# A change to a kernel

A Trainium2 kernel in Tile. Each change is traced through the code before it is run; then its result is given, and at the end why.

## The inputs

From the reference program:

~~~python
D_MODEL = 1024
BATCH = 1
SEQ = 1024
DEPTH = 2
HEAD_DIM = 64
A_Q_HEADS = 4
A_KV_HEADS = 2
A_RADIUS = 128
B_WIDTH = 256
SHORT_CONV = 3
C_HEADS = 4
C_Q_RANK = 256
C_KV_RANK = 128
C_NOPE_DIM = 64
C_ROPE_DIM = 32
C_V_DIM = 64
C_Q_BLOCK = 128
ROPE_THETA = 10000.0
D_HEADS = 4
D_PATTERNS = ((128, 1), (512, 4), (2048, 16))
REL_BUCKETS = 32
REL_MAX_DISTANCE = 1024
N_BIAS_HEADS = A_Q_HEADS + D_HEADS * len(D_PATTERNS)
MIX_WIDTH = A_Q_HEADS * HEAD_DIM + B_WIDTH + C_HEADS * C_V_DIM + D_HEADS * HEAD_DIM
IN_SPLITS = (A_Q_HEADS * HEAD_DIM, A_KV_HEADS * HEAD_DIM, A_KV_HEADS * HEAD_DIM,
             B_WIDTH, B_WIDTH, B_WIDTH,
             C_Q_RANK, C_KV_RANK, C_ROPE_DIM) + (D_HEADS * HEAD_DIM,) * (3 * len(D_PATTERNS))
IN_WIDTH = sum(IN_SPLITS)
D_FF = ((8 * D_MODEL // 3 + 127) // 128) * 128
FFN_CONV = 3
EPS = 1e-6
NEG = -1e30
kernel_name = 'hybrid_parallel_mixer_encoder'
_drawn_inputs = setup_inputs
def setup_inputs(seed: int = 0) -> dict:
    key = jax.random.key(seed)
    ks = jax.random.split(key, 18)
    f32 = jnp.float32
    def nrm(k, shape, scale):
        return jax.random.normal(k, shape, f32) * scale
    L = DEPTH
    return {
        'x': nrm(ks[0], (BATCH, SEQ, D_MODEL), 1.0),
        'c': nrm(ks[1], (BATCH, D_MODEL), 1.0),
        'positions': jnp.tile(jnp.arange(SEQ, dtype=jnp.int32)[None, :], (BATCH, 1)),
        'rel_bias': nrm(ks[2], (REL_BUCKETS, N_BIAS_HEADS), 0.5),
        'w_mod': nrm(ks[3], (L, D_MODEL, 6 * D_MODEL), 0.5 * D_MODEL ** -0.5),
        'b_mod': nrm(ks[4], (L, 6 * D_MODEL), 0.01),
        'norm_g': 1.0 + nrm(ks[5], (L, 4, D_MODEL), 0.1),
        'w_in': nrm(ks[6], (L, D_MODEL, IN_WIDTH), D_MODEL ** -0.5),
        'a_sink': nrm(ks[7], (L, A_Q_HEADS), 0.5),
        'b_conv': nrm(ks[8], (L, SHORT_CONV, B_WIDTH), SHORT_CONV ** -0.5),
        'c_norm_q': 1.0 + nrm(ks[9], (L, C_Q_RANK), 0.1),
        'c_norm_kv': 1.0 + nrm(ks[10], (L, C_KV_RANK), 0.1),
        'c_w_uq': nrm(ks[11], (L, C_Q_RANK, C_HEADS * (C_NOPE_DIM + C_ROPE_DIM)), C_Q_RANK ** -0.5),
        'c_w_ukv': nrm(ks[12], (L, C_KV_RANK, C_HEADS * (C_NOPE_DIM + C_V_DIM)), C_KV_RANK ** -0.5),
        'w_out': nrm(ks[13], (L, MIX_WIDTH, D_MODEL), MIX_WIDTH ** -0.5),
        'w_up': nrm(ks[14], (L, D_MODEL, 2 * D_FF), D_MODEL ** -0.5),
        'ffn_conv': nrm(ks[15], (L, FFN_CONV, 2 * D_FF), FFN_CONV ** -0.5),
        'w_down': nrm(ks[16], (L, D_FF, D_MODEL), D_FF ** -0.5),
    }
def setup_inputs(seed=0):
    import zlib
    import numpy as np
    out = dict(_drawn_inputs(seed))
    spreads = {}
    factors = {'a_sink': 200.0, 'c_norm_q': 8.0, 'c_norm_kv': 4.906, 'rel_bias': 4.291}
    for name, (base, spread) in spreads.items():
        noise = np.random.default_rng([zlib.crc32(name.encode()), seed]).standard_normal(out[name].shape)
        drawn = base * np.exp(spread * noise) if base else spread * noise
        out[name] = __import__('jax').numpy.asarray(drawn.astype(out[name].dtype))
    for name, factor in factors.items():
        out[name] = (out[name] * factor).astype(out[name].dtype)
    return out
~~~

## The kernel

This version passes the check below. Parts that the changes do not touch are left out, as marked.

~~~python
import math
from contextlib import ExitStack
from itertools import cycle
import numpy as np
import concourse.bass as bass
import concourse.tile as tile
from concourse import mybir
F32 = mybir.dt.float32
F32R = mybir.dt.float32r
I32 = mybir.dt.int32
AF = mybir.ActivationFunctionType
ALU = mybir.AluOpType
AX = mybir.AxisListType
PSUM = bass.MemoryType.PSUM
DRAM = bass.MemoryType.DRAM
DEPTH = 2
D = 1024
S = 1024
KT = 8
DFF = 2816
FT = DFF // 128
# ... lines 22 to 30 left out
PW = _o
# ... lines 32 to 49 left out
HALVES = (slice(0, 512), slice(512, 1024))
# ... lines 51 to 62 left out
    for off, ln, zero, st, rad, step in zip(OH_OFF, OH_LEN, OH_ZERO, OH_STRIDE, OH_RADIUS, OH_STEP):
# ... lines 64 to 67 left out
class Trunk:
    def __init__(self, ctx, tc, a):
        self.ctx, self.tc, self.nc, self.a = ctx, tc, tc.nc, a
        self.last = self.be = None
    def pool(self, name, bufs=1, **kw):
        return self.ctx.enter_context(self.tc.tile_pool(name=name, bufs=bufs, **kw))
    def tmp(self, tag):
        return self.t4.tile([128, 1026], F32, name=f"t{tag}", tag=f"t{tag}")[:, :1024]
# ... lines 76 to 80 left out
    def weight(self, src, n=1024, pool=None, tags=("wh", "wl"), eng=None, to=None):
        nc = self.nc
        raw = self.raw.tile([128, 1024], F32, name="raw", tag="raw")
# ... lines 84 to 129 left out
        for eng, acc in accs.items():
# ... lines 131 to 149 left out
    def temps(self, pool=None, tag="", x=None, more=False):
        if pool:
            bufs = {"acc": 1, "sq": 2, "t": 2 if x == "few" else 3, "x": 2}
            if more:
                bufs = {"acc": 3, "sq": 8, "t": 3, "x": 4}
            return lambda kind: pool.tile([128, 1024 if kind == "x" else 512], F32, name=kind, tag=kind + tag,
                                          bufs=bufs[kind])
        tags = {"acc": cycle("a"), "sq": cycle("bc"), "t": cycle("nbc")}
        def get(kind):
            if kind == "x":
                return x() if x else self.raw.tile([128, 1024], F32, name="raw", tag="raw")
            return self.tmp(next(tags[kind]))[:, :512]
        return get
    def setup(self):
        nc, a = self.nc, self.a
        c = self.const
        self.par = c.tile([128, PW], F32, name="par")
# ... lines 167 to 176 left out
    def open_u(self, name):
        self.uctx = ExitStack()
        self.ub = self.uctx.enter_context(self.tc.tile_pool(name=name, bufs=1, reuse_waits="tile", side="right"))
    def open_end(self):
        self.be = self.pool("be", reuse_waits="tile", side="right")
        return self.be
    def open_h(self, name):
        self.hctx = ExitStack()
        p = self.hctx.enter_context(self.tc.tile_pool(name=name, bufs=1, reuse_waits="tile", side="right"))
# ... lines 186 to 188 left out
    def open_shared(self, name):
        self.hctx = ExitStack()
        p = self.hctx.enter_context(self.tc.tile_pool(name=name, bufs=1, reuse_waits="tile", side="right"))
# ... lines 192 to 198 left out
        def mixed():
# ... lines 200 to 202 left out
        self.mixed = mixed
        return qlc, kls, rt, sc
    def tables(self):
        nc, a, tc = self.nc, self.a, self.tc
        with tc.tile_pool(name="tab", bufs=1, reuse_waits="tile") as p:
# ... lines 208 to 223 left out
    def rotary(self):
        nc, a, tc = self.nc, self.a, self.tc
        with tc.tile_pool(name="rot", bufs=1, reuse_waits="tile") as p:
# ... lines 227 to 238 left out
            def nearest(dst, src, scale):
                nc.vector.tensor_scalar(dst, src, scale, magic, op0=ALU.mult, op1=ALU.add)
                nc.vector.tensor_scalar(dst, dst, magic, None, op0=ALU.subtract)
            def fma(dst, x, s, y):
                nc.vector.scalar_tensor_tensor(dst, x, s, y, op0=ALU.mult, op1=ALU.add)
# ... lines 244 to 264 left out
            nc.vector.tensor_scalar(t, hi, -1.0, None, op0=ALU.mult)
            nc.vector.tensor_tensor(t, t, hi, op=ALU.max)
            nc.vector.tensor_scalar(t, t, -1.0, math.pi / 2, op0=ALU.mult, op1=ALU.add)
# ... lines 268 to 271 left out
            nc.vector.tensor_scalar(tbl[:, :, 32:48], tbl[:, :, 48:64], -1.0, None, op0=ALU.mult)
            nc.vector.tensor_copy(self.csk[:, :, 0:16], tbl[:, :, 0:16])
            nc.vector.tensor_copy(self.csk[:, :, 16:32], tbl[:, :, 48:64])
            for i in range(2):
                ps = self.psc.tile([128, 512], F32, name="pm", tag="psc")
                for j in range(4):
                    nc.tensor.transpose(ps[0:64, 128 * j:128 * j + 128], tbl[:, 4 * i + j, :], self.ident)
# ... lines 279 to 285 stand in the diff
            acc = room[u] if room else self.mc.tile([128, 512], F32, name="mc", tag="mc")
            for k in range(KT):
# ... lines 288 to 307 stand in the diff
        acc = mc.tile([128, n], F32, name="mc", tag="mc")
        row = mc.tile([1, 512 - n], F32, name="row", tag="row")
        ps = self.pj.tile([128, 512], F32, name="pj", tag="pj")[0:1, :512 - n]
        for k in range(KT):
            w = mr.tile([128, 512], F32, name="mr", tag="mr")
            at = 1024 * j + 512 * c
            nc.sync.dma_start(w, self.a["w_mod"][l, 128 * k:128 * k + 128, at:at + 512])
            s = self.cact[:, k:k + 1]
            if k == 0:
                nc.vector.tensor_scalar(acc, w[:, :n], s, None, op0=ALU.mult)
            else:
                nc.vector.scalar_tensor_tensor(acc, w[:, :n], s, acc, op0=ALU.mult, op1=ALU.add)
            nc.tensor.matmul(ps, s, w[:, n:], start=k == 0, stop=k == KT - 1)
        nc.scalar.activation(row, ps, AF.Copy)
        return l, j, [acc, row], 4 * c
    def mod_end(self, part):
        nc = self.nc
        l, j, accs, at = part
        ps = self.psc.tile([128, 512], F32, name="pm", tag="psc")
        blocks = [acc[:, at:at + 128] for acc in accs for at in range(0, acc.shape[1], 128)]
        for t, block in enumerate(blocks):
            nc.tensor.matmul(ps[:, t:t + 1], block, self.ones[0:block.shape[0], 0:1], start=True, stop=True)
        self.mod_put(l, j, at, len(blocks), ps)
    def mod_fold(self, part, t):
        nc = self.nc
        l, j, accs, _ = part
        r, s, m = (self.small() for _ in range(3))
        for u, acc in enumerate(accs):
            nc.vector.transpose(t, acc)
            nc.vector.tensor_reduce(r[:, 16 * u:16 * u + 16], t.rearrange("p (f i) -> p f i", i=32), axis=AX.X,
                                    op=ALU.add)
        nc.vector.tensor_copy(s[0:64], r[64:128])
        nc.vector.tensor_add(r[0:64], r[0:64], s[0:64])
        nc.vector.tensor_copy(s[0:32], r[32:64])
        nc.vector.tensor_add(r[0:32], r[0:32], s[0:32])
        for b in range(4):
            nc.vector.tensor_copy(m[32 * b:32 * b + 32, 0:8], r[0:32].rearrange("p (t b) -> p b t", b=4)[:, b])
        self.mod_put(l, j, 0, 8, m)
    def mod_put(self, l, j, at, n, m):
        nc = self.nc
        o = l * 48 + j * 8 + at
        nc.vector.tensor_add(self.mod[:, o:o + n], m[:, 0:n], self.par[:, _P["bmod"] + o:_P["bmod"] + o + n])
        g = {1: 0, 2: 1, 4: 2, 5: 3}.get(j)
        if g is not None:
            g = l * 32 + g * 8 + at
# ... lines 353 to 375 left out
    def dense_input(self, y, l, half, temp, adders):
# ... lines 377 to 389 left out
        self.t2, self.t3, self.t4w = [], [], []
        for i in range(4):
            j = 4 + i
            a, b, t12 = y[i], y[j], temp("x")
            t1, t2, t3, t4 = t12[:, n1], t12[:, n2], temp("sq"), temp("t")
# ... lines 395 to 403 left out
            for to, k, t, eng in ((self.t2, i, t2, None), (self.t4w, None, t4, nc.vector), (self.t3, j, t3, None)):
                room = self.te.tile([128, 1024], F32R, name="t4", tag=f"t4{i}") if k is None else self.new_y(k, F32R)
                self.split(room[:, n1], room[:, n2], t, eng)
                to.append((room[:, n1], room[:, n2]))
    def residual(self, y, l, g, hs, xsrc, dst, temp, adders=None, rs=None):
        nc, w = self.nc, hs.stop - hs.start
        rs = rs or self.rstd([t[:, hs] for t in y], D, temp, adders)
        for k in range(KT):
            yk = y[k][:, hs]
            if k % 2 == 0:
                xs = temp("x")[:, :2 * w]
# ... lines 415 to 422 left out
        nc.tensor.matmul(ps, wh, xh, start=first, stop=False, skip_group_check=True)
        nc.tensor.matmul(ps, wh, xl, start=False, stop=False, skip_group_check=True)
        return nc.tensor.matmul(ps, wl, xh, start=False, stop=last, skip_group_check=True)
# ... lines 426 to 438 left out
            ps = self.pj.tile([128, 512], F32, name="pj", tag="pj")
# ... lines 440 to 446 left out
        ks = [self.kp.tile([128, S], F32R, name="ks", tag="ks") for _ in range(2)]
        for half, ps in self.project(l, name, i):
# ... lines 449 to 462 left out
        for half, ps in self.project(l, name, i):
# ... lines 464 to 473 left out
    def new_v(self, tag, heads, pool=None, ones=True):
# ... lines 475 to 479 left out
        def taken(tt, h):
            at = 65 * (heads * tt + h)
            return v[:, at:at + 96]
        def put(t0, t1):
            return v[:, 65 * heads * t0:65 * heads * t1].rearrange("p (t h c) -> p t h c", h=heads, c=65)[..., 0:64]
        taken.tile = v
# ... lines 486 to 491 left out
        for half, ps in self.project(l, "av", 0):
# ... lines 493 to 500 left out
    def values(self, l, p):
# ... lines 502 to 507 left out
        room = [self.sp.tile([128, 1024], F32R, name=t, tag=t) for t in ("s20", "s21")]
        ws = [self.weight(src[:, k * w:min(k + n, KT) * w], min(n, KT - k) * w, to=room if k == n else None)
# ... lines 510 to 544 left out
    def scores(self, ps, ks, kt, q, q0, q1, first=True):
# ... lines 546 to 550 left out
        self.last = nc.tensor.matmul(ps, ks[:, c], ql[:, q0:q1], start=False, stop=True, skip_group_check=True)
    def weigh(self, o, v, h, pieces, s, n, scale=1.0, seen=None):
        nc = self.nc
        seen = set() if seen is None else seen
        for at in range(0, n, 512):
            w = min(512, n - at)
            nc.scalar.activation(s[:, at:at + w], s[:, at:at + w], AF.Exp, scale=scale)
            for tt, off, cs, co in pieces:
                if at <= off < at + w:
                    nc.tensor.matmul(o[0:96, co], v(tt, h), s[:, cs], start=co.start // 512 not in seen, stop=False,
                                     skip_group_check=True)
# ... lines 562 to 577 left out
        self.mark = nc.vector.tensor_mul(out(dst), nat(src), out(t[b:b + 64, :q]))
# ... lines 579 to 590 left out
    def half_a(self, l, h, half, ks, q, v, bias, o, es):
        nc = self.nc
        base = 512 * half
        s = self.sp.tile([128, 2048], F32, name="s", tag=next(self.turn))
        pieces, cover = [], {0: [], 1: [], 2: []}
# ... lines 596 to 601 left out
            ps = self.psc.tile([128, 512], F32, name="psc", tag="psc")
# ... lines 603 to 608 left out
        for slot, c in cover.items():
            at = 0
            for x0, x1 in sorted(c) + [(512, 512)]:
                if x0 > at:
                    nc.vector.memset(s[:, 512 * slot + at:512 * slot + x0], NEG)
                at = x1
# ... lines 615 to 636 left out
        ks = self.heads_k(l, "ak", 0, between=lambda: next(va))
# ... lines 638 to 649 left out
    def scores_d(self, p, h, ks, q):
# ... lines 651 to 653 left out
        pieces = []
        def put(off, ps, n, bc0, reps=1):
# ... lines 656 to 668 left out
                ps = self.psc.tile([128, 512], F32, name="psc", tag="psc")
# ... lines 670 to 676 left out
        elif p == 1:
            for kt in range(2):
                for i in range(0, 4, 2):
                    ps = self.psc.tile([128, 512], F32, name="psc", tag="psc")
                    for u in range(2):
# ... lines 682 to 684 left out
                        at, c0 = 1024 * kt + 256 * r, 512 * (r % 2) + r // 2
                        pieces.append((2 * r + kt, at, slice(at, at + 256), slice(c0, c0 + 511, 2)))
                    put(1024 * kt + 256 * i, ps, 512, 128 - 128 * kt, 2)
        else:
            for i in range(0, 8, 4):
                ps = self.psc.tile([128, 512], F32, name="psc", tag="psc")
                for u in range(4):
# ... lines 692 to 694 left out
                    pieces.append((j, 128 * j, slice(128 * j, 128 * j + 128), slice(c0, c0 + 509, 4)))
                put(128 * i, ps, 512, 0, 4)
        return s, pieces
    def attend_d(self, h, units, vs):
# ... lines 699 to 701 left out
        slots = [(r, s[:, at:at + 1024]) for r, (s, _) in zip(DILATION, units) for at in range(0, s.shape[1], 1024)]
# ... lines 703 to 717 left out
        for p, (s, pieces) in enumerate(units):
            self.weigh(o, vs[p], h, pieces, s, s.shape[1], seen=seen)
        den = self.denominators(o, 1024, nat, v3)
        self.store_mix(768 + 64 * h, self.normalise(None, o[0:64], 1024, 0, den, nat, v3))
    def modulations(self):
# ... lines 723 to 729 stand in the diff
        def pattern(p, i):
            ks = self.heads_k(l, f"dk{p}", i, DILATION[p])
            qs = self.heads_q(l, f"dq{p}", i, DILATION[p])
            return [self.scores_d(p, 2 * i + j, ks[j], qs[j]) for j in range(2)]
        vs, units = [], []
        for p in range(3):
            next(fill, None)
# ... lines 737 to 739 left out
        next(fill, None)
# ... lines 741 to 745 left out
    def product_b(self, l, i, t, o, halves=(0, 1)):
# ... lines 747 to 749 left out
        for half, ps in self.project(l, "bc", i, halves):
            nc.scalar.activation(t[:, 1 + 512 * half:513 + 512 * half], ps, AF.Copy)
        for half, ps in self.project(l, "bh", i, halves):
            hs = slice(1 + 512 * half, 513 + 512 * half)
            if i == 0:
                nc.scalar.activation(o[:, hs], ps, AF.Copy)
# ... lines 756 to 758 left out
    def finish_b(self, l, i, t, o):
        nc = self.nc
        o = o[:, :1024]
        self.conv3(o, t, lambda t: self.par[:, _P["bconv"] + l * 6 + t * 2 + i:_P["bconv"] + l * 6 + t * 2 + i + 1])
        for half, ps in self.project(l, "bb", i):
            hs = HALVES[half]
            if l == i == 0:
                nc.scalar.activation(t[:, hs], ps, AF.Copy)
                nc.gpsimd.tensor_mul(o[:, hs], o[:, hs], t[:, hs])
# ... lines 768 to 777 stand in the diff
        nc = self.nc
        out = {}
        for name, n, g in (("ckv", 1, _P["cnkv"] + l), ("cq", 2, _P["cnq"] + 2 * l)):
            hi = [self.lp.tile([128, S], F32R, name=f"{name}h{i}") for i in range(n)]
            lo = [self.lp.tile([128, S], F32R, name=f"{name}l{i}") for i in range(n)]
            raw = [(self.qp.tile([128, S], F32, name="raw", tag="qh") if n == 1 else
                    (self.lp if i else self.kp).tile([128, S], F32, name="raw", tag="ks")) for i in range(n)]
            for i in range(n):
                for half, ps in self.project(l, name, i):
                    nc.scalar.activation(raw[i][:, 512 * half:512 * half + 512], ps, AF.Copy)
            tags = {"acc": cycle("a"), "sq": cycle("b"), "t": cycle("n")}
            rs = self.rstd(raw, 128 * n, lambda kind: self.tmp(next(tags[kind])))
            for i in range(n):
                nc.vector.scalar_tensor_tensor(raw[i], raw[i], self.par[:, g + i:g + i + 1], rs,
                                               op0=ALU.mult, op1=ALU.mult)
                self.split(hi[i], lo[i], raw[i])
# ... lines 794 to 808 left out
    def key_rows(self, kt):
        nc = self.nc
        krh, krl = (self.lp.tile([128, S], F32R, name=n) for n in ("krh", "krl"))
        for i in range(2):
            ps = self.psc.tile([128, 512], F32, name="pm", tag="psc")
            for j in range(4):
                nc.tensor.transpose(ps[0:64, 128 * j:128 * j + 128], kt[:, 4 * i + j, :], self.ident)
            hs = slice(512 * i, 512 * i + 512)
            nc.scalar.activation(krh[64:128, hs], ps[0:64, :], AF.Copy)
# ... lines 818 to 826 left out
            ps = self.pj.tile([128, 512], F32, name="pj", tag="pj")
# ... lines 828 to 832 left out
    def group_c(self, l, lat, kr, v, wuk, wuq):
# ... lines 834 to 858 left out
                ps = self.pj.tile([128, 512], F32, name="pj", tag="pj")
# ... lines 860 to 866 left out
        ks, qs = keys(0), queries(0)
        end = lambda o, dst=None: self.normalise(dst, o[0:64], 1024, 64 if dst is not None else 0,
                                                 self.denominators(o, 1024))
        last = None
        for h in range(4):
# ... lines 872 to 881 left out
            last = o
# ... lines 883 to 888 left out
    def attend_c(self, l, h, quarter, kh, kl, qh, ql, v, o):
# ... lines 890 to 893 left out
        pieces = []
        for i in range(4):
            pool, tag = (self.pj, "pj") if i > 1 and h == 3 else (self.psc, "psc")
            ps = pool.tile([128, 512], F32, name="psc", tag=tag)
            for u in range(2):
                kt = 2 * i + u
                ts = slice(128 * kt, 128 * kt + 128)
                with self.behind():
                    self.last = self.mm3(ps[:, 256 * u:256 * u + 256], kh[:, ts], kl[:, ts], qh[:, qs],
                                         ql[:, qs], u == 0, True)
                pieces.append((kt, 256 * kt, slice(256 * kt, 256 * kt + 256), qs))
            nc.scalar.activation(s[:, 512 * i:512 * i + 512], ps, AF.Copy)
# ... lines 906 to 913 left out
        for eng, c0, c1 in ((nc.vector, 0, 4), (nc.gpsimd, 7, 8), (nc.vector, 4, 7)):
            s3 = s[:, 256 * c0:256 * c1].rearrange("p (s q) -> p s q", q=256)
            eng.tensor_sub(s3, s3, m.unsqueeze(1).broadcast_to([128, c1 - c0, 256]))
        self.weigh(o, v, h, pieces, s, 2048, 96.0 ** -0.5)
    def mixer(self, l):
        tc, nc = self.tc, self.nc
        with ExitStack() as e:
            def p(n, b, ctx=e, **kw):
                return ctx.enter_context(tc.tile_pool(name=f"{n}{l}", bufs=b, reuse_waits="tile", **kw))
            self.cp = p("cp", 1)
            self.vp, self.kp, self.qp = p("vp", 1), p("kp", 3), p("qp", 2)
            with ExitStack() as e2:
                self.qlp, self.bp, self.sp = p("qlp", 1, e2), p("bp", 1, e2), p("sp", 1, e2)
                self.vst = p("vst", 2, e2)
                self.ql = [self.qlp.tile([128, S], F32R, name=f"ql{h}") for h in range(2)]
                for h in range(2):
                    nc.gpsimd.memset(self.ql[h][64 - 64 * h:128 - 64 * h].bitcast(F32), 0.0)
                self.turn = cycle(("s00", "s01", "s10"))
# ... lines 932 to 935 left out
            tb, ob = (self.kp.tile([128, 1026], F32, name="u", tag="ks") for _ in range(2))
# ... lines 937 to 941 left out
            self.cs = self.lp.tile([128, S], F32, name="cs")
            nc.vector.memset(self.cs[0:64, :], 1.0)
            nc.sync.dma_start(self.cs[64:128, :], self.csd)
            self.finish_b(l, 1, tb, ob)
            kr = self.key_rows(self.key_rope())
# ... lines 947 to 952 stand in the diff
            self.group_c(l, lat, kr, v, wuk, wuq)
    def project_out(self, l, y, between):
        nc = self.nc
        order = ORDER_MIX
        with self.tc.tile_pool(name=f"wo{l}", bufs=1, reuse_waits="tile") as wo:
            def load(m, eng=None):
                at = (None, ("wh", "wl")) if m < 2 else (self.fw, ("uh", "ul")) if m < 5 else (wo, (f"oh{m}", f"ol{m}"))
                return self.weight(self.a["w_out"][l, m], 1024, *at, eng=eng)
            ws = [load(m) for m in range(2)]
# ... lines 962 to 964 left out
            for half in range(2):
                hs = HALVES[half]
# ... lines 967 to 969 left out
            ws += [load(m, nc.vector) for m in range(2, 4)]
            def products(half, ms, pools, turns):
                hs = HALVES[half]
                ps = [pool.tile([128, 512], F32, name="pw", tag=tag) for pool, tag in pools]
                for i, k in sorted(((i, k) for i in range(len(ms)) for k in order),
                                   key=lambda t: order.index(t[1]) if turns else t[0]):
                    w, ks = ws[ms[i]], slice(128 * k, 128 * k + 128)
                    self.mm3(ps[i], w[0][:, ks], w[1][:, ks], self.hh[k][:, hs], self.hl[k][:, hs],
                             k == order[0], k == order[-1])
                    if k == order[-1]:
                        nc.scalar.activation(y[ms[i]][:, hs], ps[i], AF.Copy)
            pj, psc = (self.pj, "pj"), (self.psc, "psc")
            products(0, range(4), (pj, pj, psc, psc), True)
            ws += [load(m) for m in range(4, 8)]
            for m in range(4, 8):
                products(0, (m,), (pj,), False)
            between[0]()
            for m in (2, 3, 4, 5, 0, 1, 6, 7):
                products(1, (m,), (pj,), False)
                if m == 0:
                    between[1]()
    def pair(self, dt=F32R):
        pool, tags = ((self.fw, ("uh", "ul")), (self.w, ("wh", "wl")))[next(self.turn)]
# ... lines 993 to 998 left out
    def up_weight(self, l, t):
        return self.weight(self.a["w_up"][l, t], to=self.pair())
    def quarter(self, ps, w, at, xs, first=True, last=True, order=None):
        nc = self.nc
        for i, (xh, xl) in enumerate(xs):
            ks = slice(at + 128 * i, at + 128 * i + 128)
            nc.tensor.matmul(ps, w[0][:, ks], xh, start=first and i == 0, stop=False, skip_group_check=True)
            nc.tensor.matmul(ps, w[0][:, ks], xl, start=False, stop=False, skip_group_check=True)
        for i, (xh, _) in enumerate(xs):
            ks = slice(at + 128 * i, at + 128 * i + 128)
            nc.tensor.matmul(ps, w[1][:, ks], xh, start=False, stop=last and i == len(xs) - 1, skip_group_check=True)
    def dense_up(self, l, early):
        nc, tc = self.nc, self.tc
        n1, n2 = HALVES
        b11 = [(self.hh[i][:, n1], self.hl[i][:, n1]) for i in range(4)]
        b21 = [(self.hh[i][:, n1], self.hl[i][:, n1]) for i in range(4, 8)]
        b22 = [(self.hh[i][:, n2], self.hl[i][:, n2]) for i in range(4, 8)]
# ... lines 1016 to 1026 stand in the diff
                u = pool.tile([128, 1026], F32, name="u", tag=tag)
# ... lines 1028 to 1043 stand in the diff
                raw = self.raw.tile([128, 1024], F32, name="raw", tag="raw")
                nc.sync.dma_start(raw, self.a["w_up"][l, FT + t])
                a11, a12, a21, a22 = (r[:, h] for r in (gate, raw) for h in HALVES)
                w1 = self.pair() if whole else None
                w2, w3 = self.pair(), self.pair()
                if whole:
                    self.split(*w1, gate)
                w4 = [a2p.tile([128, 512], F32R, name=t, tag=t) for t in ("vh", "vl")]
                s1, s2 = sums[:, 0:512], sums[:, 512:1024]
                nc.vector.tensor_add(s1, a21, a22)
                nc.vector.tensor_sub(s2, s1, a11)
                self.split(*w4, a22)
                nc.vector.tensor_sub(a21, a11, a21)
                nc.vector.tensor_sub(a22, a12, s2)
# ... lines 1058 to 1114 stand in the diff
        with tc.tile_pool(name=f"dq{l}", bufs=4, reuse_waits="tile") as dq:
# ... lines 1116 to 1123 stand in the diff
                    pool, *tags = pools[n]
                    yield [pool.tile([128, 1024], F32R, name=t, tag=t) for t in tags]
            def load(ks, names):
                room = pairs(names)
                ops = []
                for k in ks:
                    rows = slice(128 * k, 128 * k + 128)
                    wd = self.weight(self.a["w_down"][l, rows, :], to=next(room))
                    act = self.fetch(self.actd[rows, :], next(room), nc.vector if k % 2 else None)
                    ops.append((wd, act))
                return ops
            def load_half(ks, hs, names):
                room = pairs(names)
                wds = [self.weight(self.a["w_down"][l, 128 * k:128 * k + 128, :], to=next(room)) for k in ks]
                ops = []
                for k, wd, t in zip(ks, wds, next(room)):
                    act = t[:, 0:512], t[:, 512:1024]
                    self.fetch(self.actd[128 * k:128 * k + 128, hs], act, nc.vector if k % 2 else None)
                    ops.append((wd, act))
                return ops
            def multiply(ps, ops, m, cs):
                ms, n = slice(128 * m, 128 * m + 128), len(ops)
                for i, (wd, act) in enumerate(ops):
# ... lines 1147 to 1152 stand in the diff
                    else:
                        po, ps = None, [self.psc.tile([128, 512], F32, name="psc", tag="psc") for _ in range(2)]
                    for half in range(2):
                        multiply(ps[half], ops, m, HALVES[half])
                    for d, p in [(y[m], po)] if po else [(y[m][:, h], q) for h, q in zip(HALVES, ps)]:
                        self.mark = nc.vector.tensor_copy(d, p) if first else nc.vector.tensor_add(d, d, p)
            def some(ops, hs, cs, begun=None):
                for m in range(8):
                    pool, tag = (self.pj, "pj") if m % 2 else (self.psc, "psc")
                    ps = pool.tile([128, 512], F32, name="pd", tag=tag)[:, :cs.stop - cs.start]
                    multiply(ps, ops, m, cs)
# ... lines 1164 to 1190 stand in the diff
                some(ops, HALVES[0], HALVES[0])
                ended, rest = HALVES[0], slice(768, 1024)
                for hs in slice(512, 768), rest:
                    todo = []
                    some(ops, hs, hs, lambda: todo.append(end(ended)))
                    with tc.issue_after(self.mark.ins):
                        todo[0]()
# ... lines 1198 to 1212 stand in the diff
        self.const = self.pool("const")
        self.raw, self.w = self.pool("raw", 2), self.pool("w", 2)
        self.t4, self.sm = self.pool("t4"), self.pool("sm", 8)
        self.pj, self.psc = self.pool("pj", 2, space=PSUM), self.pool("psc", 2, space=PSUM)
        self.po = self.pool("po", 2, space=PSUM)
        dram = self.pool("dram", 1, space=DRAM)
        self.mixd = dram.tile([D, S], F32, name="mixd")
        self.xd = dram.tile([D, S], F32, name="xd")
# ... lines 1221 to 1226 stand in the diff
        xsrc = a["x"]
        def residuals(name):
            ctx = ExitStack()
            p = ctx.enter_context(tc.tile_pool(name=name, bufs=1, reuse_waits="tile"))
            self.new_y = lambda k, dt=F32: p.tile([128, S], dt, name="y", tag=f"y{k}")
# ... lines 1232 to 1236 left out
        with tc.tile_pool(name="m0", bufs=10, reuse_waits="tile") as mr, \
                tc.tile_pool(name="m1", bufs=2, reuse_waits="tile") as mc, \
                tc.tile_pool(name="n0", bufs=1, reuse_waits="tile") as bd:
            temps = [self.temps(bd, str(half)) for half in range(2)]
            def stats(half):
                for k in range(KT):
                    nc.sync.dma_start(y[k][:, HALVES[half]], xsrc[128 * k:128 * k + 128, HALVES[half]])
                return self.rstd([t[:, HALVES[half]] for t in y], D, temps[half], (nc.vector,))
            rs = [stats(0), stats(1)]
            for c in range(2):
                for j in (1, 0):
                    self.mod_end(self.mod_both(0, j, c, mr, mc))
                for half in range(2):
                    self.modulated(y, 0, 0, 0, HALVES[half], temps[half], None, rs[half], range(4 * c, 4 * c + 4))
        self.tables()
        ctx.close()
        for l in range(DEPTH):
            self.mixer(l)
            ctx, y = residuals(f"y{l}")
            t = self.temps()
            def token_half(half, t):
                return (lambda: self.residual(y, l, 1, HALVES[half], xsrc, self.xd, t, adders[half]),
                        lambda: self.dense_input(y, l, half, t, adders[half]))
# ... lines 1260 to 1265 stand in the diff
                        for part in token_half(1, self.temps(bd, x="few")):
                            part()
                    self.dense_up(l, early)
                def layer_end(hs):
                    half, end = hs.start // 512, l == DEPTH - 1
                    xt = lambda: self.fw.tile([128, 1024], F32, name="x", tag="ul")
                    if end:
                        t = self.temps(self.be or self.open_end(), more=True)
# ... lines 1274 to 1283 stand in the diff
                    def apply():
                        self.residual(y, l, 3, hs, self.xd, a["out"] if end else self.xd, t, rs=rs)
                        if not end:
                            self.modulated(y, l + 1, 0, 0, hs, t, adders[half])
                    return apply
                y = [self.new_y(k) for k in range(KT)]
                self.dense_down(l, y, layer_end)
            ctx.close()
            xsrc = self.xd
def prepare(inputs):
# ... lines 1294 to 1298 left out
    a["par"] = c(np.concatenate([
# ... lines 1300 to 1346 left out
~~~

## The check

Each version is built for the chip and then run in the instruction-level simulator with its race detector on. The run must end, and the outputs must be finite and agree with the reference within bounds. A version can fail by a data race, a semaphore race, a deadlock, NaN or inf, wrong values, a read of memory that it has not written, or a refusal by the build. The simulator fills memory that was never written with NaN and refuses most reads of bytes that still belong to an earlier tile. Tile gives a tile its slot at its first write; tiles of one tag take their slots in the order in which the code first writes them, while other ready work may be reordered; a deadlock over slots is found when the kernel is built.

## Change 1, to the kernel above

~~~diff
--- before.py
+++ after.py
@@ -279,7 +279,7 @@
                 cs = self.tmp("n")[0:64, :512]
                 nc.vector.tensor_copy(cs, ps[0:64, :])
                 nc.sync.dma_start(self.csd[:, 512 * i:512 * i + 512], cs)
-    def mod_sum(self, l, j, room=None):
+    def mod_pieces(self, l, j, room=None):
         nc = self.nc
         accs = []
         for u in range(2):
@@ -288,20 +288,26 @@
                 if room:
                     w = room[2 + (8 * u + k) % (len(room) - 2)]
                 else:
-                    w = self.mr.tile([128, 512], F32, name="mr", tag=f"mr{u}")
+                    w = self.mr.tile([128, 512], F32, name="mr", tag="mr")
                 at = 1024 * j + 512 * u
                 nc.sync.dma_start(w, self.a["w_mod"][l, 128 * k:128 * k + 128, at:at + 512])
                 s = self.cact[:, k:k + 1]
-                if u and not room:
-                    nc.scalar.activation(w if k else acc, w, AF.Copy, scale=s)
-                    if k:
-                        nc.gpsimd.tensor_add(acc, acc, w)
-                elif k == 0:
+                if k == 0:
                     nc.vector.tensor_scalar(acc, w, s, None, op0=ALU.mult)
                 else:
                     nc.vector.scalar_tensor_tensor(acc, w, s, acc, op0=ALU.mult, op1=ALU.add)
+                yield
             accs.append(acc)
         return l, j, accs, 0
+    def modulate(self, jobs):
+        for l, j in jobs:
+            part = yield from self.mod_pieces(l, j)
+            self.mod_fold(part, self.mr.tile([128, 512], F32, name="mr", tag="mr"))
+            yield
+    def advance(self, n):
+        with self.tc.issue_after(self.mark.ins):
+            for _ in range(n):
+                next(self.pieces, None)
     def mod_both(self, l, j, c, mr, mc):
         nc = self.nc
         n = 128
@@ -723,7 +729,12 @@
         tiles = [self.sp.tile([128, 2048], F32, name="room", tag=t) for t in ("s10", "s11")]
         room = [t[:, at:at + 512] for t in tiles for at in range(0, 2048, 512)]
         for j in (2, 4, 3):
-            part = self.mod_sum(0, j, room)
+            pieces = self.mod_pieces(0, j, room)
+            try:
+                while True:
+                    next(pieces)
+            except StopIteration as done:
+                part = done.value
             yield
             self.mod_fold(part, room[2])
     def group_d(self, l, fill):
@@ -768,10 +779,13 @@
             else:
                 nc.vector.tensor_mul(o[:, hs], o[:, hs], ps)
         nc.sync.dma_start(self.mixd[256 + 128 * i:384 + 128 * i, :], o)
-    def conv3(self, o, t, cw):
+    def conv3(self, o, t, cw, scalar=False):
         nc = self.nc
         n = o.shape[1]
-        nc.vector.tensor_scalar(o, t[:, 0:n], cw(0), None, op0=ALU.mult)
+        if scalar:
+            nc.scalar.activation(o, t[:, 0:n], AF.Copy, scale=cw(0))
+        else:
+            nc.vector.tensor_scalar(o, t[:, 0:n], cw(0), None, op0=ALU.mult)
         for i in (1, 2):
             nc.vector.scalar_tensor_tensor(o, t[:, i:i + n], cw(i), o, op0=ALU.mult, op1=ALU.add)
     def latents(self, l):
@@ -947,6 +961,9 @@
             v = self.values_c(lat, wuk)
             self.hctx.close()
             self.uctx.close()
+            if l == 0:
+                self.mods = ExitStack()
+                self.mc, self.mr = (p(n, 2, self.mods, side="right") for n in ("mc", "mr"))
             self.qlc, kls, rt, self.sc = self.open_shared(f"hmid{l}")
             self.kls = cycle(kls)
             self.rt = [rt[:, 512 * i:512 * i + 512] for i in range(2)]
@@ -1016,11 +1033,12 @@
         t1 = [(self.hh[i][:, n2], self.hl[i][:, n2]) for i in range(4)]
         t2, t3, t4 = self.t2, self.t3, self.t4w
         c1, c2 = slice(1, 513), slice(513, 1025)
-        ahead = 5
-        with tc.tile_pool(name=f"ux{l}", bufs=4, reuse_waits="tile") as ux, \
+        ahead = 8
+        kept = self.kept
+        with tc.tile_pool(name=f"ux{l}", bufs=2, reuse_waits="tile") as ux, \
                 tc.tile_pool(name=f"u2{l}", bufs=2, reuse_waits="tile") as u2p, \
                 tc.tile_pool(name=f"a2{l}", bufs=1, reuse_waits="tile") as a2p:
-            places = cycle(("tc", "tn", "ux", "ux", "ux", "ux"))
+            places = cycle(("tc", "tn", "ux", "ux"))
             def u_tile():
                 tag = next(places)
                 pool = ux if tag == "ux" else self.t4
@@ -1028,16 +1046,14 @@
                 nc.gpsimd.memset(u[:, 0:1], 0.0)
                 nc.gpsimd.memset(u[:, 1025:1026], 0.0)
                 return u
-            def begin(w1, between=None):
-                u = u_tile()
+            def begin(u, w1, between=None):
                 x = self.pj.tile([128, 512], F32, name="pj", tag="pj")
                 self.quarter(x, w1, 0, b11)
                 nc.scalar.activation(u[:, c2], x, AF.Copy)
                 if between:
-                    between(u)
+                    between()
                 self.quarter(x, w1, 512, b21, False)
                 nc.scalar.activation(u[:, c1], x, AF.Copy)
-                return u
             def sums(t, whole):
                 gate, sums = self.pair(F32)
                 nc.sync.dma_start(gate, self.a["w_up"][l, t])
@@ -1058,57 +1074,79 @@
                 self.split(*w2, sums)
                 self.split(*w3, raw)
                 return w1, w2, w3, w4
-            def rest(u, w2, w3, w4, uv):
-                state = {}
-                def head(u, mixed=False):
-                    yb = self.psc.tile([128, 512], F32, name="psc", tag="psc")
+            class Pair:
+                def __init__(p, u, ws):
+                    p.u, p.uv = u, u_tile()
+                    _, p.w2, p.w3, p.w4 = ws
+                    p.y, p.x = self.psc.tile([128, 512], F32, name="psc", tag="psc"), None
                     zw = self.po.tile([128, 1024], F32, name="po", tag="po")
-                    z, w = zw[:, 0:512], zw[:, 512:1024]
-                    u2 = u2p.tile([128, 512], F32, name="u2", tag="u2")
-                    jobs = ((yb, w2, 512, t2), (z, w2, 0, t1), (w, w4, 0, t4))
-                    if mixed:
-                        for i in range(4):
-                            for ps, wx, at, xs in jobs:
-                                ks = slice(at + 128 * i, at + 128 * i + 128)
-                                for a, b in ((0, 0), (0, 1), (1, 0)):
-                                    nc.tensor.matmul(ps, wx[a][:, ks], xs[i][b], start=i == a == b == 0,
-                                                     stop=i == 3 and a == 1, skip_group_check=True)
+                    p.z, p.w = zw[:, 0:512], zw[:, 512:1024]
+                    p.u2 = u2p.tile([128, 512], F32, name="u2", tag="u2")
+                    p.p4 = (p.w, p.w4, 0, t4)
+                def taken(p):
+                    nc.vector.tensor_add(p.u2, p.y, p.u[:, c2])
+                    nc.scalar.activation(p.uv[:, c2], p.z, AF.Copy)
+                def head(p):
+                    self.quarter(p.y, p.w2, 512, t2)
+                    self.quarter(p.z, p.w2, 0, t1)
+                    self.quarter(*p.p4)
+                    p.taken()
+                def tail(p):
+                    u, uv = p.u, p.uv
+                    if p.x is None:
+                        self.quarter(p.y, p.w3, 0, t3, False)
+                        nc.vector.tensor_add(uv[:, c1], p.y, u[:, c2])
                     else:
-                        for job in jobs:
-                            self.quarter(*job)
-                    nc.vector.tensor_add(u2, yb, u[:, c2])
-                    nc.scalar.activation(uv[:, c2], z, AF.Copy)
-                    state.update(y=yb, z=z, w=w, u2=u2)
-                def tail(u):
-                    yb, z, w, u2 = (state[k] for k in ("y", "z", "w", "u2"))
-                    self.quarter(yb, w3, 0, t3, False)
-                    nc.vector.tensor_add(uv[:, c1], yb, u[:, c2])
-                    self.quarter(z, w3, 512, b22, False)
-                    nc.vector.tensor_add(u[:, c2], z, u2)
-                    nc.vector.tensor_add(uv[:, c2], uv[:, c2], uv[:, c1])
-                    nc.vector.tensor_add(uv[:, c1], uv[:, c1], w)
-                return head, tail
+                        nc.vector.tensor_add(uv[:, c1], p.x, p.u2)
+                    self.quarter(p.z, p.w3, 512, b22, False)
+                    nc.vector.tensor_add(u[:, c2], p.z, p.u2)
+                    nc.gpsimd.tensor_add(uv[:, c2], uv[:, c2], uv[:, c1])
+                    nc.vector.tensor_add(uv[:, c1], uv[:, c1], p.w)
+                    return u, uv
             def gated(t, us):
                 cv = [self.tmp(x) for x in "ab"]
                 for o, u, m in zip(cv, us, (t, FT + t)):
                     base = _P["fconv"] + l * 132 + m
-                    self.conv3(o, u, lambda i: self.par[:, base + 44 * i:base + 44 * i + 1])
+                    self.conv3(o, u, lambda i: self.par[:, base + 44 * i:base + 44 * i + 1], True)
                 nc.scalar.activation(cv[0], cv[0], AF.Gelu_apprx_tanh)
-                nc.vector.tensor_mul(cv[0], cv[0], cv[1])
+                self.mark = nc.vector.tensor_mul(cv[0], cv[0], cv[1])
                 nc.sync.dma_start(self.actd[128 * t:128 * t + 128, :], cv[0])
-            begun = [begin(early[t] if t < len(early) else self.up_weight(l, t)) for t in range(ahead)]
-            for t in range(FT):
-                w1, w2, w3, w4 = sums(t, t >= ahead)
+            for t in range(ahead):
+                u = u_tile()
+                begin(u, early[t] if t < len(early) else self.up_weight(l, t))
+                nc.scalar.dma_start(kept[128 * t:128 * t + 128, :], u[:, 1:1025])
+            def kept_pair(t):
+                ws, u = sums(t, False), u_tile()
+                nc.sync.dma_start(u[:, 1:1025], kept[128 * t:128 * t + 128, :])
+                return Pair(u, ws)
+            two = [kept_pair(t) for t in range(2)]
+            jobs = []
+            for p in two:
+                p.x = self.pj.tile([128, 512], F32, name="pj", tag="pj")
+                jobs += [(p.y, p.w2, 512, t2), (p.z, p.w2, 0, t1), (p.x, p.w3, 0, t3)]
+            jobs.insert(2, two[0].p4)
+            for i in range(4):
+                for ps, w, at, xs in jobs:
+                    ks = slice(at + 128 * i, at + 128 * i + 128)
+                    for a, b in ((0, 0), (0, 1), (1, 0)):
+                        nc.tensor.matmul(ps, w[a][:, ks], xs[i][b], start=i == a == b == 0, stop=i == 3 and a == 1,
+                                         skip_group_check=True)
+            self.quarter(*two[1].p4)
+            for p in two:
+                p.taken()
+            for t, p in enumerate(two):
+                gated(t, p.tail())
+            for t in range(2, FT):
                 if t < ahead:
-                    u, uv = begun[t], u_tile()
-                    head, tail = rest(u, w2, w3, w4, uv)
-                    head(u, t == 0)
+                    p = kept_pair(t)
+                    p.head()
                 else:
-                    uv = u_tile()
-                    head, tail = rest(None, w2, w3, w4, uv)
-                    u = begin(w1, head)
-                tail(u)
-                gated(t, (u, uv))
+                    ws, u = sums(t, True), u_tile()
+                    p = Pair(u, ws)
+                    begin(u, ws[0], p.head)
+                gated(t, p.tail())
+                if t >= ahead:
+                    self.advance(3)
     def dense_down(self, l, y, end):
         nc, tc = self.nc, self.tc
         last = l == DEPTH - 1
@@ -1116,8 +1154,10 @@
             self.hctx.close()
             right = ExitStack()
             dp = right.enter_context(tc.tile_pool(name=f"dp{l}", bufs=8, reuse_waits="tile", side="right"))
-            self.mc, self.mr = (right.enter_context(tc.tile_pool(name=f"{n}{l}", bufs=b, reuse_waits="tile",
-                                                                 side="right")) for n, b in (("mc", 2), ("mr", 1)))
+            if last:
+                self.mc, self.mr = (right.enter_context(tc.tile_pool(name=f"{n}{l}", bufs=2, reuse_waits="tile",
+                                                                     side="right")) for n in ("mc", "mr"))
+                self.pieces = self.modulate([(l, 5)])
             pools = {"f": (self.fw, "uh", "ul"), "w": (self.w, "wh", "wl"), "q": (dq, "qh", "ql"), "p": (dp, "ph", "pl")}
             def pairs(names):
                 for n in names:
@@ -1147,6 +1187,8 @@
                     self.mm3(ps, wd[0][:, ms], wd[1][:, ms], act[0][:, cs], act[1][:, cs], i == 0, i == n - 1)
             def whole(ops, first):
                 for m in range(8):
+                    if m:
+                        self.advance(1 if len(ops) < 4 else 2)
                     if m % 3 < 2:
                         po = self.po.tile([128, 1024], F32, name="po", tag="po")
                         ps = [po[:, 0:512], po[:, 512:1024]]
@@ -1164,27 +1206,11 @@
                     self.mark = nc.vector.tensor_add(y[m][:, hs], y[m][:, hs], ps)
                     if begun and m == 0:
                         begun()
-            steps = [(2, "fwfw"), (4, "p" * 8), (4, "qqqqfwff")] + \
-                ([(2, "pppp")] * 4 if last else [(4, "p" * 8)])
-            mods = {0: (0, 5), 1: (1, 1), 2: (1, 0), 3: (1, 2), 4: (1, 4), 5: (1, 3)} if not last else {1: (1, 5)}
-            part, k = None, 0
-            def background(step):
-                if part:
-                    with tc.issue_after(self.mark.ins):
-                        self.mod_fold(part, self.mr.tile([128, 512], F32, name="mr", tag="mr0"))
-                if step in mods:
-                    return self.mod_sum(*mods[step])
-            step = 0
-            for n, names in steps:
-                ops = load(range(k, k + n), names)
-                whole(ops, k == 0)
-                part = background(step)
-                step += 1
-                if n == 4 and not last:
-                    part = background(step)
-                    step += 1
+            k = 0
+            for n, names in [(2, "fwfw"), (4, "p" * 8), (4, "qqqqfwff")] + \
+                    ([(2, "pppp")] * 4 if last else [(4, "p" * 8), (2, "wwqq")]):
+                whole(load(range(k, k + n), names), k == 0)
                 k += n
-            part = background(step)
             if last:
                 ops = load(range(k, FT), "wwqqqqff")
                 right.close()
@@ -1198,15 +1224,16 @@
                     ended = hs
                 end(rest)()
             else:
-                final = [range(at, at + 2) for at in range(k, FT, 2)]
-                whole_half = slice(0, 512)
-                room = ("wwq", "qqq")
-                for j, ks in enumerate(final):
-                    some(load_half(ks, HALVES[0], room[j % 2]), HALVES[0], whole_half)
+                final, part = [range(at, at + 2) for at in range(k, FT, 2)], slice(0, 512)
+                for ks in final:
+                    some(load_half(ks, HALVES[0], "ppp"), HALVES[0], part)
+                while next(self.pieces, self) is not self:
+                    pass
                 right.close()
+                rest = [load_half(ks, HALVES[1], names) for ks, names in zip(final, ("wwq", "qqq", "fff"))]
                 end(HALVES[0])()
-                for j, ks in enumerate(final):
-                    some(load_half(ks, HALVES[1], room[j % 2]), HALVES[1], whole_half)
+                for ops in rest:
+                    some(ops, HALVES[1], part)
                 end(HALVES[1])()
     def run(self):
         nc, tc, a = self.nc, self.tc, self.a
@@ -1221,6 +1248,7 @@
         self.brow = dram.tile([16, OH_W], F32, name="brow")
         self.csd = dram.tile([64, S], F32, name="csd")
         self.actd = dram.tile([DFF, S], F32, name="actd")
+        self.kept = dram.tile([1024, S], F32, name="kept")
         self.vd = [dram.tile([S, 260], F32, name=f"vd{p}") for p in range(2)]
         self.brep = [dram.tile([4, 128, n], F32, name=f"brep{i}") for i, n in enumerate(OH_LEN)]
         self.setup()
@@ -1260,6 +1288,7 @@
             with tc.tile_pool(name=f"fw{l}", bufs=3, reuse_waits="tile") as self.fw:
                 self.project_out(l, y, token_half(0, t))
                 self.turn = cycle((0, 0, 0, 1, 1))
+                self.pieces = self.modulate([(0, 5), (1, 1), (1, 0), (1, 2), (1, 4), (1, 3)] if l == 0 else [])
                 with tc.tile_pool(name=f"te{l}", bufs=1, reuse_waits="tile") as self.te:
                     early = [self.up_weight(l, t) for t in range(2)]
                     with tc.tile_pool(name=f"bd{l}", bufs=1, reuse_waits="tile", side="right") as bd:
@@ -1274,10 +1303,9 @@
                     elif half:
                         t = lambda kind: xt() if kind == "x" else self.fw.tile([128, 512], F32, name=kind, tag="uh")
                     else:
-                        raw = lambda: self.raw.tile([128, 1024], F32, name="raw", tag="raw")
-                        turn = cycle((raw, xt))
-                        t = self.temps(x=lambda: next(turn)())
+                        t = self.temps()
                     if not (half or end):
+                        self.mods.close()
                         self.open_u(f"ub{l + 1}")
                         self.open_h(f"hin{l + 1}")
                     rs = self.rstd([k[:, hs] for k in y], D, t, adders[half])
~~~

### Trace

1. Hunks in order.
 - `mod_sum` becomes the generator `mod_pieces`: one `mr` tag instead of `mr0`/`mr1`, all arithmetic on VectorE, a `yield` per k. `modulate` and `advance` are new.
 - `modulations` drives the generator to its end.
 - `conv3` can make its first tap on ScalarE.
 - `mixer(0)` opens `mc` and `mr` (2 slots each, right side) in `self.mods`.
 - `dense_up`: `ahead` 8, `ux` 4 to 2 slots, DRAM `kept`, class `Pair`, the first two pairs interleaved, `advance(3)` per late t.
 - `dense_down`: new `mc`/`mr` only for the last layer, `advance` in `whole`, new step list, new second-half loading.
 - `run`: `kept` is allocated, `self.pieces` created, half 0 uses plain `temps()`, `self.mods.close()`.

2. Generator plumbing. `modulations` catches `StopIteration` and takes `done.value`, which is `(l, j, accs, 0)`; `mod_fold` unpacks four. With `room`, acc is `room[0]`/`room[1]` and w cycles over rooms 2 to 7, as before. `modulate` uses `self.mc`/`self.mr` only at its first `next`; in layer 0 that is in `dense_up`, after `mixer(0)` set them. In layer 1 the list is empty until `dense_down` makes `modulate([(l, 5)])` after its own pools.

3. Are all modulations finished before use? A job costs 16 yields plus one after the fold, 17; six jobs cost 102. `dense_up` supplies t=8..21, 14 × 3 = 42. `whole` in layer 0 has lengths 2,4,4,4,2, hence 7+14+14+14+7 = 56, together 98. The remainder is drained by `while next(self.pieces, self) is not self`, before `end(HALVES[0])()`, which needs (0,5), (1,1), (1,0). Layer 1 needs 17 and gets 7+14+14+4×7 = 63. Complete on both layers.

4. Slots of `mc` and `mr`. A job holds two accs in two `mc` slots; w alternates over two `mr` slots, and the fold takes one more `mr` tile after the last w was read. The next job's acc waits for the fold that reads the old one, which was issued earlier. `issue_after(self.mark.ins)` ties VectorE work to a mark already issued: `gated` sets it on `tensor_mul`, and `whole` calls `advance` only for m≥1. All edges point backward, so no cycle.

5. Right-side stack. `mods` opens after `self.uctx.close()` and before `open_shared`. In layer 0 `hctx` closes at the start of `dense_down`, `dp` opens and closes in `right`, then `layer_end` runs `self.mods.close()` before `open_u`/`open_h`. That is last in, first out. Layer 1 skips `mods`. The added bytes are 4 × 2 KiB = 8 KiB from the late mixer up to `dense_down`; `ux` gives back 2 × 4128. The totals in the mixer and in `project_out` depend on omitted lines and cannot be formed.

6. `kept`. Rows `128*t` for t=0..7 fill exactly 1024. Each is written by `nc.scalar.dma_start(kept[...], u[:, 1:1025])` after both halves of u were copied (c2, then c1). `kept_pair` takes a fresh u, memsets columns 0 and 1025, and loads 1:1025, so all 1026 columns are written. `kept` is a Tile DRAM tile, so write then read, and layer 1's overwrite after layer 0's reads, are tracked with semaphores. The Trainium skill's DMA page says queue order alone does not order dependent DMAs; the tracked waits do.

7. `u_tile` rotation: tc, tn, ux, ux. Eight u tiles make two rounds, so pair 0 gets tc/tn and pair 1 both ux. Pair 2 reuses tc/tn after `gated(0)`. The four live tiles fit.

8. PSUM in the interleaved start. Two y fill `psc`, two zw of two banks fill `po`, two x fill `pj`: 2+4+2 = 8 banks. Each of y, z, w, x owns a bank, so the interleaved `start` flags clear no other group's bits by the Trainium skill's PSUM page.

9. Operand pairs: turn 0,0,0,1,1. Two early plus six up weights use indices 0..7. Pair 0: gate 8 (w), w2 9 (w), w3 10 (fw). Pair 1: gate 11 (fw), w2 12 (fw), w3 13 (w). Index 13 takes the slot of 8, free after pair 0's sums were split. fw holds 10, 11, 12. There are slots for both pairs' w2 and w3 together without waiting on the interleaved matmuls.

10. w4 is different: `a2p` has one slot for `vh`/`vl`, and both pairs need one. Does that lock? `split(*w4, a22)` of pair 1 waits for the last read of pair 0's w4. `tensor_sub(a22, a12, s2)` must follow that split, and w3 of pair 1 is split from raw after it. So pair 1's x matmuls at i=0 wait for pair 0's p4 at i=3, yet in code order x1 at i=0 stands before p4 at i=1..3. With a fixed TensorE order this is a cycle. But p4 of pair 0 writes its own bank w and reads w4 and t4, all ready; nothing links it to pair 1's sums. Ready work may be reordered, so the remaining p4 matmuls issue while x1 is blocked, the slot is released, and w4, then w3 of pair 1 follow. Pair 1's p4 stands after the loop and pair 0's was inserted among the jobs; no dependency closes the ring.

11. Arithmetic of `Pair`. u2 = y + u[c2] with y = w2·t2. Old: uv[c1] = y + w3·t3 + u[c2]; new for the first two: x + u2, the same sum with x = w3·t3. `taken` reads u[c2] and z before `tail` overwrites u[c2] or accumulates w3·b22 into z. The GpSimd add touches only uv, in SBUF. For t≥8 `begin` calls `p.head` after c2 is written and before c1, as before.

12. `conv3` on ScalarE: Copy with a `[P,1]` scale gives t·cw(0), legal by the Trainium skill's ScalarE page (scale may be a per-partition pointer). It writes all of o, then VectorE adds two taps.

13. `dense_down` layer 0: k reaches 16, final is (16,17), (18,19), (20,21). First halves use nine `p` pairs over eight slots, rotating after use. `rest` takes w 2, q 1+3 = 4, f 3, exactly the slots. While it is held, half 0's temps now use raw and t4 only, so no `ul` is requested. Half 1 uses fw after `rest` was consumed.

14. Weighing: no certain fault appears. The riskiest access is pair 1's write of `vh`/`vl` in the single slot; `jobs.insert(2, two[0].p4)`, with independent banks and reorderable matmuls, closes it. Left open is the unseen space total and the build's scheduling of step 10. The forecast is a pass.

Verdict before the run: it passes the check (chance of passing: 72 in 100).

### Result

The version passed the check. It also gave the right result on a Trainium2 chip.

## Why change 1 passed

A near version read memory that it had not written, or went out of bounds:

~~~text
RuntimeError: Attempt to read data for sbuf tensor gm_103 (id: 12) accessed memory that's uninitialized
~~~

From that version to this one:

~~~diff
--- before.py
+++ after.py
@@ -1155,4 +1155,8 @@
             right = ExitStack()
             dp = right.enter_context(tc.tile_pool(name=f"dp{l}", bufs=8, reuse_waits="tile", side="right"))
+            if last:
+                self.mc, self.mr = (right.enter_context(tc.tile_pool(name=f"{n}{l}", bufs=2, reuse_waits="tile",
+                                                                     side="right")) for n in ("mc", "mr"))
+                self.pieces = self.modulate([(l, 5)])
             pools = {"f": (self.fw, "uh", "ul"), "w": (self.w, "wh", "wl"), "q": (dq, "qh", "ql"), "p": (dp, "ph", "pl")}
             def pairs(names):
~~~

Most easily broken: the gate modulation of the last layer, job `(1, 5)`. `run` now gives layer 1 an empty list: `self.modulate([(0, 5), ... (1, 3)] if l == 0 else [])`. The layer 0 list, `mod_both` and `modulations` cover every other pair; none holds `(1, 5)`. Its only source is `self.pieces = self.modulate([(l, 5)])` under `if last:` in `dense_down`, with `mc` and `mr` opened just above. Its 17 trips fit in the 63 that `whole` offers in layer 1, so `mod_put` runs for j = 5 before `layer_end` needs it.

The near version lacks exactly that block. Its `advance` calls then draw on an exhausted generator, and `next(self.pieces, None)` hides this. `mod_put` maps j = 5 to g = 3, so layer 1's last group of eight gate columns stays unwritten, and the simulator refuses the read of `gm_103`. That this tile is filled just after `if g is not None` is likely, since those lines are left out. The rule, that memory must be written before it is read, is the checker's and shows in the message.

The `vh`/`vl` slot shared by the first two pairs held as well: the build found no deadlock.

The trace in hindsight. The forecast was right. Steps 2 and 3 decided it: the layer 1 list is empty until `dense_down` supplies `(l, 5)`, and 17 trips fit in 63. The recount agrees: 102 trips for six jobs, 42 + 56 = 98 in layer 0, and the drain loop for the remaining 4. Step 14 named `vh`/`vl` as the riskiest place, while the near version failed in the job supply that steps 2 and 3 had closed. The result settles the open doubts: the space totals of step 5, which depend on left-out lines, and the scheduling around `jobs.insert(2, two[0].p4)` in step 10, which rested on ready matmuls being reordered.

To carry over. When background work moves into a generator advanced with `next(self.pieces, None)`, list every job the consumers need and find who supplies each one per layer, because an exhausted or empty generator ends silently. Then count that the advances or a drain loop finish each job before its first reader.
